# A change to a kernel

A Trainium2 kernel in raw Bass for eight cores. Each change is traced through the code before it is run; then its result is given, and at the end why.

## The inputs

From the reference program:

~~~python
D_MODEL = 1024
BATCH = 1
SEQ = 2048
DEPTH = 2
GRID_W = 64
CTX_LEN = 256
N_EVEN = (DEPTH + 1) // 2
N_ODD = DEPTH // 2
EPS = 1e-6
ROPE_BASE = 10000.0
RET_HEADS = 4
RET_DK = 128
RET_DV = 128
RET_QK_W = RET_HEADS * RET_DK
RET_W = RET_HEADS * RET_DV
RET_CHUNK = 128
POOL_GROUPS = 4
POOL_GC = 128
POOL_W = POOL_GROUPS * POOL_GC
POOL_WINDOWS = (2, 4, 8, 16)
EVEN_IN = 2 * RET_QK_W + 2 * RET_W + 2 * POOL_W
EVEN_OUT = RET_W + POOL_W
DIFF_HEADS = 8
DIFF_DH = 64
DIFF_DV = 2 * DIFF_DH
DIFF_QK_W = DIFF_HEADS * 2 * DIFF_DH
DIFF_W = DIFF_HEADS * DIFF_DV
ODD_IN = 2 * DIFF_QK_W + 2 * DIFF_W
Q_BLOCK = 128
kernel_name = "hybrid_retention_pool_diffattn_prefix_dit"
_drawn_inputs = setup_inputs
def setup_inputs(seed: int = 0) -> dict:
    key = jax.random.key(seed)
    ks = jax.random.split(key, 18)
    f32 = jnp.float32
    d = D_MODEL
    base_decay = jnp.log(-jnp.log1p(-(2.0 ** (-5.0 - jnp.arange(RET_HEADS, dtype=f32)))))
    return {
        "x": jax.random.normal(ks[0], (BATCH, SEQ, d), f32),
        "c": jax.random.normal(ks[1], (BATCH, d), f32),
        "ctx": jax.random.normal(ks[2], (BATCH, CTX_LEN, d), f32),
        "c_ctx": jax.random.normal(ks[3], (d,), f32),
        "ada_w": jax.random.normal(ks[4], (DEPTH, d, 3 * d), f32) * (0.5 * d ** -0.5),
        "ada_b": jax.random.normal(ks[5], (DEPTH, 3 * d), f32) * 0.01,
        "norm_pre": 1.0 + 0.05 * jax.random.normal(ks[6], (DEPTH, d), f32),
        "norm_post": 1.0 + 0.05 * jax.random.normal(ks[7], (DEPTH, d), f32),
        "ev_w_in": jax.random.normal(ks[8], (N_EVEN, d, EVEN_IN), f32) * d ** -0.5,
        "ev_w_out": jax.random.normal(ks[9], (N_EVEN, EVEN_OUT, d), f32) * EVEN_OUT ** -0.5,
        "ret_decay_logit": base_decay[None, None, :] + 0.05 * jax.random.normal(ks[10], (N_EVEN, 2, RET_HEADS), f32),
        "pool_w": jax.random.normal(ks[11], (N_EVEN, POOL_GROUPS, POOL_GC, POOL_GC), f32) * POOL_GC ** -0.5,
        "pool_scale": 1.0 + 0.1 * jax.random.normal(ks[12], (N_EVEN, POOL_W), f32),
        "od_w_in": jax.random.normal(ks[13], (N_ODD, d, ODD_IN), f32) * d ** -0.5,
        "od_w_out": jax.random.normal(ks[14], (N_ODD, DIFF_W, d), f32) * DIFF_W ** -0.5,
        "diff_lambda": 0.1 * jax.random.normal(ks[15], (N_ODD, 4, DIFF_DH), f32),
        "diff_subln": 1.0 + 0.05 * jax.random.normal(ks[16], (N_ODD, DIFF_DV), f32),
    }
def setup_inputs(seed=0):
    import zlib
    import numpy as np
    out = dict(_drawn_inputs(seed))
    spreads = {}
    factors = {'ada_b': 2.869, 'norm_post': 2.847, 'pool_scale': 3.073, 'diff_subln': 3.677}
    for name, (base, spread) in spreads.items():
        noise = np.random.default_rng([zlib.crc32(name.encode()), seed]).standard_normal(out[name].shape)
        drawn = base * np.exp(spread * noise) if base else spread * noise
        out[name] = __import__('jax').numpy.asarray(drawn.astype(out[name].dtype))
    for name, factor in factors.items():
        out[name] = (out[name] * factor).astype(out[name].dtype)
    return out
~~~

## The kernel

This version passes the check below. Parts that the changes do not touch are left out, as marked.

~~~python
import math
from contextlib import ExitStack
import numpy as np
import concourse.bass as bass
from concourse import mybir
F32 = mybir.dt.float32
F32R = mybir.dt.float32r
ALU = mybir.AluOpType
ACT = mybir.ActivationFunctionType
AX = mybir.AxisListType.X
P = 128
D = 1024
KC = D // P
# ... lines 14 to 36 left out
PASSES = [
# ... lines 38 to 47 left out
NP_ = len(PASSES)
# ... lines 49 to 108 left out
def build(nc, A, out):
# ... lines 110 to 112 left out
    qk0 = dram("qk0", (NT, P, D))
    vg0 = dram("vg0", (NT, P, D))
# ... lines 115 to 118 left out
    x1 = dram("x1", (T, D))
# ... lines 120 to 122 left out
    g1 = dram("g1", (OWN, D))
# ... lines 124 to 126 left out
    def weight_chunk(p, k):
        return w_in[p][0].rearrange("(k c) (m n) -> k c m n", c=P, n=D)[k, :, w_col[p], :]
    ctx = ExitStack()
    def sb(name, shape, dt=F32, at=ctx):
        return at.enter_context(nc.sbuf_tensor(name, shape, dt))
    def sem(name):
        return ctx.enter_context(nc.semaphore(name))
    with ctx:
# ... lines 135 to 142 left out
        gate_post = sb("gate_post", [P, 3, D])
# ... lines 144 to 171 left out
        ada = sb("ada", [P, ADA_SLOTS, 2 * D], at=setup_bufs)
# ... lines 173 to 177 left out
        whi[1] = sb("whi1", [P, KC, D], F32R, set1)
        wlo[1] = sb("wlo1", [P, KC, D], F32R, set1)
        mid = ExitStack()
        mid_start = nc.sbuf_bytes_remaining
        x_in = sb("x_in_s", [P, 2, D], at=mid)
        x_n = sb("x_n", [P, D], at=mid)
        x_sq_start = nc.sbuf_bytes_remaining
        x_sq = sb("x_sq", [P, D], at=mid)
        rope_in = sb("rope_in", [P, 2, 2 * P], at=mid)
        t_sin_start = nc.sbuf_bytes_remaining
        t_sin = sb("t_sin", [P, D], at=mid)
        yT_hi = sb("yT_hi", [P, KC, P], F32R, mid)
        yT_lo = sb("yT_lo", [P, KC, P], F32R, mid)
        idle_end = nc.sbuf_bytes_remaining
        w_raw = sb("w_raw", [P, W_SLOTS, D], at=mid)
        t_cos = sb("t_cos", [P, D], at=mid)
        kept_start = nc.sbuf_bytes_remaining
        y_out = sb("y_out", [P, 2, D], at=mid)
        a_start = nc.sbuf_bytes_remaining
        x_first = [part.bitcast(F32).rearrange("p k n -> p (k n)") for part in (yT_hi, yT_lo)]
        a_raw = sb("a_raw", [P, 2, KC, P], at=mid)
        a_hi, a_lo = [None, None], [None, None]
        for j in range(2):
            a_hi[j] = sb(f"a_hi{j}", [P, KC, P], F32R, mid)
            a_lo[j] = sb(f"a_lo{j}", [P, KC, P], F32R, mid)
            a_split = a_split if j else nc.sbuf_bytes_remaining
        mid_set0 = nc.sbuf_bytes_remaining
        set0 = ExitStack()
        whi[0] = sb("whi0", [P, KC, D], F32R, set0)
        wlo[0] = sb("wlo0", [P, KC, D], F32R, set0)
        mid_end = nc.sbuf_bytes_remaining
        set0.close()
        mid.close()
        ret = ExitStack()
        def skip_to(place, at):
            skipped = nc.sbuf_bytes_remaining - place
            assert skipped >= 0, "the buffers before it run into what is kept"
            if skipped:
                sb(f"kept_{place}", [P, skipped // 4], at=at)
        pg_in = sb("pg_in", [P, 2, D], at=ret)
        halo_in = sb("halo_in", [P, 2, P], at=ret)
        skip_to(x_sq_start, ret)
        back_in = sb("back_in", [P, 2, RH, P], at=ret)
        rel = sb("rel_s", [P, 4, P], at=ret)
        dec_rows = sb("dec_rows_s", [P, 2, P], at=ret)
        e_rel = sb("e_rel", [P, 2, RH, P], at=ret)
        q_dec = sb("q_dec", [P, 2, RH, P], at=ret)
        decay_mask = sb("decay_mask", [P, RH, P], at=ret)
        assert nc.sbuf_bytes_remaining >= idle_end, "the retention's tables are made while pass 2 runs"
        pool_own = sb("pool_own_s", [P, 3, PG, P], at=ret)
        pool_halo = sb("pool_halo_s", [P, 3, PG, 2, EDGE], at=ret)
        pool_w = sb("pool_w_s", [P, PG, P], at=ret)
        pool_scale = sb("pool_scale_s", [P, PG * P], at=ret)
        skip_to(kept_start + 4 * D, ret)
        qk_in = [sb("qk_in0", [P, D], at=ret), None]
        assert nc.sbuf_bytes_remaining == kept_start
        skip_to(mid_set0, ret)
        qk_in[1] = sb("qk_in1", [P, D], at=ret)
        vg_in = sb("vg_in", [P, 2, D], at=ret)
        fwd_state = sb("fwd_state", [P, 2, RH, P], at=ret)
        k_scaled = sb("k_scaled", [P, 2, RH, P], at=ret)
        qkT = sb("qkT", [P, 2, RH, P], at=ret)
        qT_dec = sb("qT_dec", [P, 2, 2, RH, P], at=ret)
        sc_masked = sb("sc_masked", [P, 2, RH, P], at=ret)
        head_sum = sb("head_sum", [P, RH], at=ret)
        head_mean = sb("head_mean", [P, RH], at=ret)
        o_cent = sb("o_cent", [P, RH, P], at=ret)
        o_sq = sb("o_sq", [P, RH, P], at=ret)
        head_var = sb("head_var", [P, RH], at=ret)
        head_var2 = sb("head_var2", [P, RH], at=ret)
        head_rstd = sb("head_rstd", [P, RH], at=ret)
        o_norm = sb("o_norm", [P, RH, P], at=ret)
        mix = sb("mix", [P, KC, P], at=ret)
        gate_scaled = sb("gate_scaled", [P, PG * P], at=ret)
        poolT = sb("poolT", [P, PG, P], at=ret)
        mixT_s = sb("mixT_s", [P, KC, P], at=ret)
        assert nc.sbuf_bytes_remaining >= mid_end, "retention runs past weight set 0"
        ret.close()
        set1.close()
        att = ExitStack()
        k_st = [None, None]
        prob = sb("prob", [P, 3, T], at=att)
        v_in = sb("v_in", [P, 2, NT, P], at=att)
        k_st[1] = sb("k_st1", [P, 2, T], F32R, att)
        g_in = sb("g_in", [P, 2, P], at=att)
# ... lines 263 to 269 stand in the diff
        den_part = sb("den_part", [P, 2], at=att)
        denom = sb("denom", [P, 2], at=att)
        lam_den = sb("lam_den", [P, 1], at=att)
        rden = sb("rden", [P, 2, 2], at=att)
        ratio = sb("ratio", [P, 2, 1], at=att)
        o_s = sb("o_s", [P, 2, P], at=att)
        o_sq1 = sb("o_sq1", [P, P], at=att)
        o_ss = sb("o_ss", [P, 2, 1], at=att)
# ... lines 278 to 283 stand in the diff
        skip_to(a_split, att)
        w_att = sb("w_att", [P, 2, D], at=att)
        assert nc.sbuf_bytes_remaining >= mid_set0, "attention runs into weight set 0"
        att.close()
        ps = ctx.enter_context(nc.psum_tensor("ps", [P, 8, HB], F32))
        y_ps = [ps[:, 2 * j:2 * j + 2, :] for j in range(2)]
        tp_ps = [ps[:, 4 + 2 * j:6 + 2 * j, :] for j in range(2)]
        s_const = sem("s_const")
        s_ada = [sem(f"s_ada{j}") for j in range(ADA_SLOTS)]
        s_ada_used = sem("s_ada_used")
        s_mod_rows = sem("s_mod_rows")
        s_mod_cols = sem("s_mod_cols")
        s_c_in = sem("s_c_in")
        s_c_rows = sem("s_c_rows")
        s_mod_in = [sem(f"s_mod_in{j}") for j in range(MOD_SLOTS)]
        s_mod = sem("s_mod")
        s_fin = sem("s_fin")
        s_diag = sem("s_diag")
        s_gate_ps = sem("s_gate_ps")
        s_gate = sem("s_gate")
        s_more = sem("s_more")
        s_set = sem("s_set")
        s_sete = sem("s_sete")
        s_stage = sem("s_stage")
        s_w_first = [sem(f"s_w_first{c}") for c in range(KC)]
        s_w_in = [sem(f"s_w_in{j}") for j in range(W_SLOTS)]
        s_own_a = [sem(f"s_own_a{j}") for j in range(QT)]
        s_own_x = [sem(f"s_own_x{j}") for j in range(QT)]
        s_w_hi = sem("s_w_hi")
        s_w_att_in = [sem(f"s_w_att_in{j}") for j in range(2)]
        s_w_lo_dve = sem("s_w_lo_dve")
        s_w_lo_pool = sem("s_w_lo_pool")
        s_a_in = [sem(f"s_a_in{j}") for j in range(2)]
        s_x_in = [sem(f"s_x_in{j}") for j in range(2)]
        s_x_first = [sem(f"s_x_first{j}") for j in range(2)]
        s_rope_in = [sem(f"s_rope_in{j}") for j in range(2)]
        s_ss = sem("s_ss")
        s_ms = sem("s_ms")
        s_rstd = sem("s_rstd")
        s_xn = sem("s_xn")
        s_xT = sem("s_xT")
        s_mo = sem("s_mo")
        s_hi = sem("s_hi")
        s_split = sem("s_split")
        s_mm = sem("s_mm")
        s_tsin = sem("s_tsin")
        s_y = sem("s_y")
        s_y2 = sem("s_y2")
        s_yTp = sem("s_yTp")
        s_yTh = sem("s_yTh")
        s_yTs = sem("s_yTs")
        s_st = [sem(f"s_st{j}") for j in range(2)]
        s_hst = [sem(f"s_hst{j}") for j in range(2)]
        s_yst = sem("s_yst")
        s_ss2 = sem("s_ss2")
        s_ms2 = sem("s_ms2")
        s_rstd2 = sem("s_rstd2")
        s_res = sem("s_res")
        block = ctx.enter_context(nc.Block())
        def is_norm(q):
            return q["src"] == "norm"
        def is_load(q):
            return q["src"] == "load"
        def is_rope(q):
            return q["post"] == "rope"
# ... lines 349 to 352 left out
        def keeps_T(q):
# ... lines 354 to 360 left out
        def chunks_loaded(p, i, j):
            if p + 1 >= NP_ - 1:
# ... lines 363 to 366 left out
            if i >= KC:
                return [(p + 2, c) for c in range(W_SLOTS)] if j == 1 and p + 2 < NP_ - 1 and short(p + 1) else []
            return [(p + 1, i)] if j == 1 else []
        def chunks_split(p, i, j):
            if p + 1 >= NP_ - 1:
# ... lines 372 to 375 left out
        def split_on_dve(p, c):
            return c % 2 == 0 if p == 0 else short(p - 1) and p < NP_ - 1
# ... lines 378 to 385 left out
        def is_own(p):
            return p < NP_ and bool(PASSES[p].get("own"))
        def base(p, want=lambda q: True):
            return tiles_before(p, want)
        def yT_stored(n):
            return 32 * min(n, NT) + 64 * max(n - NT, 0)
# ... lines 392 to 398 left out
        def prepared(p):
            return p in (BACK + 1, NP_ - 1)
# ... lines 401 to 429 left out
        def act_setup(e):
# ... lines 431 to 445 left out
            e.activation(mod_rows[:, 0:D], mod_ps[:, 0:D], ACT.Copy).then_inc(s_mod_rows, 1)
# ... lines 447 to 466 left out
        def dve_setup(e):
# ... lines 468 to 496 left out
            e.tensor_copy(mod_rows[:, D:], mod_ps[:, D:]).then_inc(s_mod_rows, 1)
# ... lines 498 to 611 left out
        def sp_back_load(e, i, j):
            if i == 0 and j == 0:
                for s in s_st:
                    e.wait_ge(s, 8 * base(BACK, lambda r: not keeps_T(r)))
# ... lines 616 to 653 left out
        def wait_y_out_free(e, p, L, i, j, first):
            prev = PASSES[p] if not first else PASSES[p - 1] if p else None
            if prev is None:
                return
            if keeps_T(prev):
                e.wait_ge(s_yTp, base(p, keeps_T) + (0 if first else L - 1))
            else:
                e.wait_ge(s_st[j], 16 * (base(p, lambda q: not keeps_T(q)) // 2 + (0 if first else i)))
        def half(b):
            return slice(b * HB, (b + 1) * HB)
        def last_of_all(p, L):
            return (p, L) == (NP_ - 1, QT - 1)
        def act_reads(q):
            return q["post"] in ("gate", "silu")
        def wait_y_ps_free(e, p, L, j, first):
            prev = PASSES[p] if not first else PASSES[p - 1] if p else None
            if prev is None:
# ... lines 671 to 680 left out
        def early(p):
            return p < NP_ and is_load(PASSES[p]) and not is_resid(PASSES[p])
        def ahead(p):
            return 0 < p < NP_ and is_norm(PASSES[p])
# ... lines 685 to 690 left out
        def sp_load(e, p, L, i, j, first):
            q = PASSES[p]
            t0 = q["tiles"][0]
            if is_norm(q):
                if not first:
                    e.wait_ge(s_xn, base(p, is_norm) + L - 1)
                if ahead(p):
                    e.wait_ge(s_y, base(p) + j - 1)
                    e.wait_ge(s_st[j], 8 * base(p, lambda r: not keeps_T(r)))
# ... lines 700 to 711 left out
        def sp_x_first(e, p):
            for j in range(2):
                e.wait_ge(s_st[j], 16 * (base(p - 1, lambda r: not keeps_T(r)) // 2 + 1))
                e.dma_start(x_first[j], x1.rearrange("(t p) d -> t p d", p=P)[j]).then_inc(s_x_first[j], 16)
        def sp_late(e, p, L, i, j, first):
# ... lines 717 to 724 left out
            if is_resid(q) and p != NP_ - 1:
# ... lines 726 to 735 left out
        def sp_store(e, p, L, j):
            q = PASSES[p]
            if keeps_T(q):
                e.wait_ge(s_yTs, base(p, keeps_T) + L + 1)
                if q["name"] == "k1":
                    for x, part in enumerate((yT_hi, yT_lo)):
                        dst = kT1[:, :, x].rearrange("h d (t p) -> t d h p", p=P)[L]
                        e.dma_start(dst, part.bitcast(F32)[:, :, :]).then_inc(s_yst, 16)
                    return
                for dst, part in zip(qT1, (yT_hi, yT_lo)):
                    for x in range(2):
                        rows = dst[:, :, x].rearrange("h d (t p) -> t d h p", p=P)[L]
                        e.dma_start(rows, part.bitcast(F32)[:, :, :]).then_inc(s_yst, 16)
# ... lines 749 to 765 left out
            if dst is None:
# ... lines 767 to 771 left out
        def sp_pass(e, p):
# ... lines 773 to 780 left out
            def body(i, first, last):
                for j in range(2):
# ... lines 783 to 789 left out
                    elif not last:
                        sp_load(e, p, L + 2, i + 1, j, False)
                    if last and j == 1 and p == MOD_PASS - 1:
                        sp_conditionings(e)
                    if last and j == 0 and ahead(p + 1):
                        sp_x_first(e, p + 1)
                    if is_norm(q) and not (last and j == 1):
# ... lines 797 to 799 left out
                    if last and early(p + 1) and not is_own(p + 1):
# ... lines 801 to 803 left out
                    if not (last and j == 1):
# ... lines 805 to 809 left out
                    if p == BACK:
                        sp_ret_early(e, L)
                        if not (last and j == 1):
# ... lines 813 to 815 left out
            if p == NP_ - 2:
                sp_att_early(e, 1)
            pairs(p, body)
            if p == NP_ - 3:
# ... lines 820 to 851 left out
        def pool_main(e, p, L, i, j, first):
# ... lines 853 to 859 left out
            if is_resid(q):
# ... lines 861 to 866 left out
                if p == NP_ - 1:
# ... lines 868 to 871 left out
                cols = half(0) if last_of_all(p, L) else slice(0, D)
                e.tensor_tensor(y_out[:, j, cols], t_sin[:, cols], x_in[:, j, cols], ALU.add).then_inc(s_y, 1)
        def pool_pass(e, p):
            nt = PASSES[p]["tiles"][1]
            if p == NP_ - 1:
# ... lines 877 to 881 left out
            def body(i, first, last):
                for j in range(2):
                    if not last:
# ... lines 885 to 887 left out
                    if last and j == 1 and is_own(p + 1) and not is_own(p):
# ... lines 889 to 891 left out
                    if p == BACK and not (last and j == 1):
# ... lines 893 to 901 left out
        def act_square(e, p, i, j):
            x, loaded, count = x_tile(p, i, j)
            e.wait_ge(loaded, count)
            e.activation(x_sq[:, :], x, ACT.Square, scale=D ** -0.5, accum_out=ss[:, j])\
# ... lines 906 to 917 left out
        def act_hi(e, p, L, i, j):
            if is_norm(PASSES[p]):
                e.wait_ge(s_mo, base(p, is_norm) + L + 1)
            elif p == NP_ - 1:
# ... lines 922 to 929 left out
        def act_main(e, p, L, i, j, first):
            q = PASSES[p]
            y = y_ps[j].rearrange("p b n -> p (b n)")
            if L and keeps_T(q):
                act_yT(e, p, L - 1)
            if L == 0 and keeps_T(PASSES[p - 1]):
# ... lines 936 to 944 left out
            if is_resid(q):
                e.wait_ge(s_y, base(p) + L)
                e.wait_ge(s_mm, 2 + base(p) + L + 1)
                e.activation(t_cos[:, :], y, ACT.Square, scale=D ** -0.5, accum_out=ss2[:, j]).then_inc(s_ss2, 1)
        def act_yT(e, p, L):
            nT = base(p, keeps_T) + L
            ge(e, s_yst, yT_stored(nT))
            e.wait_ge(s_yTp, nT + 1)
            e.activation(yT_hi[:, :, :], tp_ps[1].rearrange("p b (k n) -> p (b k) n", n=P), ACT.Copy).then_inc(s_yTh, 1)
        def act_pass(e, p):
# ... lines 955 to 959 left out
            def body(i, first, last):
                for j in range(2):
# ... lines 962 to 969 left out
                    elif not (last and j == 1):
                        act_look(e, p, L + 1, i + j, 1 - j, not last)
# ... lines 972 to 975 left out
                    if last and ahead(p + 1):
# ... lines 977 to 999 left out
        def dve_mo(e, p, L, i, j, stream):
            q = PASSES[p]
            if is_norm(q):
# ... lines 1003 to 1008 left out
                for k in range(KC):
                    last = e.tensor_scalar(a_raw[:, j, k, :], xT[:, k, :], scale[:, l, k, stream:stream + 1],
                                           shift[:, l, k, stream:stream + 1], ALU.mult, ALU.add)
                last.then_inc(s_mo, 1)
# ... lines 1013 to 1015 left out
        def dve_main(e, p, L, i, j, first):
# ... lines 1017 to 1020 left out
            if is_rope(q):
# ... lines 1022 to 1025 left out
                c = rope_in[:, j, 0:hd].unsqueeze(1).to_broadcast([P, D // hd, hd])
# ... lines 1027 to 1031 left out
                for b in range(2):
                    sv = s[:, :, b, :].unsqueeze(1).to_broadcast([P, D // hd, 2, hd // 4])
                    last = e.tensor_tensor(tv[:, :, :, b, :], yv[:, :, :, 1 - b, :], sv, ALU.mult)
                last.then_inc(s_tsin, 1)
            if q["post"] in ("gate", "copy"):
                w = HB if q["post"] == "gate" else D
                wait_y_out_free(e, p, L, i, j, first)
                if q["post"] == "gate":
                    e.wait_ge(s_y2, base(p, act_reads) + L + 1)
                e.wait_ge(s_mm, 2 + base(p) + L + 1)
                e.tensor_copy(y_out[:, j, 0:w], y[:, 0:w]).then_inc(s_y, 1)
            if q["post"] == "silu":
                wait_y_out_free(e, p, L, i, j, first)
                e.wait_ge(s_y2, base(p, act_reads) + L + 1)
                e.tensor_tensor(y_out[:, j, :].rearrange("p (h d) -> p h d", d=P),
                                t_cos.rearrange("p (h d) -> p h d", d=P),
                                subln[:, 1:2, :].to_broadcast([P, AH, P]), ALU.mult).then_inc(s_y, 1)
            if is_resid(q):
                g = 2 if q["layer"] else 0 if first else 1
                e.wait_ge(s_y, base(p) + L)
                nr = base(p, is_resid) + L
                e.wait_ge(s_rstd2, nr + 1)
                if last_of_all(p, L):
                    for b in range(2):
                        e.scalar_tensor_tensor(out=t_sin[:, half(b)], in0=y[:, half(b)], scalar=rstd2[:, j],
                                               in1=gate_post[:, g, half(b)], op0=ALU.mult, op1=ALU.mult).then_inc(s_res, 1)
                    e.wait_ge(s_own_x[j], 16)
                    e.wait_ge(s_res, nr + 2)
                    e.tensor_tensor(y_out[:, j, half(1)], t_sin[:, half(1)], x_in[:, j, half(1)], ALU.add)\
                        .then_inc(s_res, 1)
                    return
                e.scalar_tensor_tensor(out=t_sin[:, :], in0=y, scalar=rstd2[:, j], in1=gate_post[:, g, :],
                                       op0=ALU.mult, op1=ALU.mult).then_inc(s_res, 1)
        def dve_yT(e, p, L):
            nT = base(p, keeps_T) + L
            ge(e, s_yst, yT_stored(nT))
            e.wait_ge(s_yTh, nT + 1)
            e.tensor_tensor(yT_lo[:, :, :], tp_ps[1].rearrange("p b (k n) -> p (b k) n", n=P), yT_hi[:, :, :],
                            ALU.subtract).then_inc(s_yTs, 1)
        def dve_pass(e, p):
            if p == 3:
                e.wait_ge(s_gate, len(GATES))
            if p == 0:
                dve_mo(e, 0, 0, 0, 0, 0)
                first_lo(e, 0)
                dve_lo(e, 0, 0, 0)
                for c in range(2, KC, 2):
                    first_lo(e, c)
                    if c == 2:
                        dve_mo(e, 0, 1, 0, 1, 0)
            elif not early(p) and not ahead(p) and not prepared(p):
                dve_look(e, p, 0, 0, 0, 0)
            def body(i, first, last):
                for j in range(2):
                    L = 2 * i + j
                    if short(p) and j == 1:
                        for c in chunks_split(p, i, j):
                            weights_lo(e, p + 1, c)
                    if p == 0 and L == 0:
                        dve_lo(e, 0, 1, 1)
                    elif p == BACK + 1 and L == 0:
                        pass
                    elif not (last and j == 1):
                        dve_look(e, p, L + 1, i + j, 1 - j, 0 if first and j == 0 else 1)
                    elif early(p + 1) or ahead(p + 1):
                        dve_look(e, p + 1, 0, 0, 0, 0)
                    if p == BACK and not (first and j == 0):
                        dve_back(e, L - 1, 1 - j)
                    if short(p) and j == 0:
                        for c in chunks_split(p, i, j):
                            weights_lo(e, p + 1, c)
                    if p == MOD_PASS:
# ... lines 1104 to 1111 stand in the diff
                        dve_yT(e, p - 1, PASSES[p - 1]["tiles"][1] - 1)
                    dve_main(e, p, L, i, j, first)
            if p == BACK:
                e.wait_ge(s_xn, base(p, is_norm))
                e.memset(x_sq[:, 0:HB], 0.0).then_inc(s_b_S, 1)
            pairs(p, body)
        def pe_xT(e, p, L):
            nn = base(p, is_norm) + L
            ge(e, s_mo, nn)
            e.wait_ge(s_xn, nn + 1)
            xT = tp_ps[0].rearrange("p b (k n) -> p (b k) n", n=P)
            for k in range(KC):
                last = e.transpose(xT[:, k, :], x_n[:, k * P:(k + 1) * P], ident[:, :])
            last.then_inc(s_xT, 1)
        def pe_yT(e, p, L, j):
            nT = base(p, keeps_T) + L
            ge(e, s_yTs, nT)
            e.wait_ge(s_y, base(p) + L + 1)
            y = tp_ps[1].rearrange("p b (k n) -> p (b k) n", n=P)
            for k in range(KC):
                last = e.transpose(y[:, k, :], y_out[:, j, k * P:(k + 1) * P], ident[:, :])
            last.then_inc(s_yTp, 1)
        def pe_tile(e, p, L, j, first, last_tile):
            q = PASSES[p]
            wait_y_ps_free(e, p, L, j, first)
            e.wait_ge(s_split, 2 + base(p) + L + 1)
            hi, lo = whi[p % 2], wlo[p % 2]
            for k in range(KC):
                if p == 0 and L == 0:
                    e.wait_ge(*weights_done(0, k))
                for a, w in ((a_hi[j], hi), (a_hi[j], lo), (a_lo[j], hi)):
                    for b in range(2):
                        mm = e.matmul(y_ps[j][:, b, :], a[:, k, :], w[:, k, b * HB:(b + 1) * HB],
                                      start=(k == 0 and a is a_hi[j] and w is hi),
                                      stop=(k == KC - 1 and a is a_lo[j]))
                if k == 5 and L and keeps_T(q):
                    pe_yT(e, p, L - 1, 1 - j)
                if k == 5 and L == 0 and keeps_T(PASSES[p - 1]):
                    pe_yT(e, p - 1, PASSES[p - 1]["tiles"][1] - 1, 1)
                if k == (3 if ahead(p) and L == 1 else 1) and is_norm(q) and not last_tile:
                    pe_xT(e, p, L + 1)
                if k == 1 and last_tile and ahead(p + 1):
                    pe_xT(e, p + 1, 0)
                if k == 3 and p == MOD_PASS + 1 and L == 0:
                    pe_gate(e, 2)
                if k == 1 and p == BACK + 1 and L == 0:
                    turn_mix_ret(e, NT - 2)
                if k == 6 and p == BACK + 1 and L == 0:
                    turn_mix_ret(e, NT - 1)
                    stage_left(e)
                if k == 5 and p == NP_ - 1 and L == 0:
                    pe_att_end(e)
                    stage_left(e)
                if k == 3 and p == BACK and not (first and j == 0):
                    pe_back(e, L - 1, 1 - j)
            mm.then_inc(s_mm, 1)
            if prepared(p) and L == 0:
                stage_over(e, 2 if p == BACK + 1 else 4)
        def pe_pass(e, p):
            nt = PASSES[p]["tiles"][1]
            if p:
                e.wait_ge(*weights_done(p, KC - 1))
            def body(i, first, last):
                for j in range(2):
                    pe_tile(e, p, 2 * i + j, j, first, last and j == 1)
# ... lines 1177 to 1181 left out
        s_rv = sem("s_rv")
# ... lines 1183 to 1254 left out
        def dve_ret_early(e, L):
# ... lines 1256 to 1259 left out
            e.tensor_tensor(e_rel[:, 1], e_rel[:, 1], rel[:, 3:4, :].to_broadcast([P, RH, P]), ALU.mult).then_inc(s_rv, 1)
            e.wait_ge(s_rv, 1)
            e.tensor_tensor(decay_mask[:, :, :], decay_mask[:, :, :], e_rel[:, 1], ALU.add).then_inc(s_rv, 1)
# ... lines 1263 to 1498 left out
        s_S = sem("s_S")
        s_mx = sem("s_mx")
# ... lines 1501 to 1507 left out
        s_Te = sem("s_Te")
        s_pv = sem("s_pv")
        s_o1 = sem("s_o1")
        s_osq = sem("s_osq")
        s_oms = sem("s_oms")
        s_ors = sem("s_ors")
        s_og = sem("s_og")
        S_ps = ps[:, 0:5, :].rearrange("p b n -> p (b n)")
        T_ps = [ps[:, 5 + b, :].rearrange("p (k n) -> p k n", n=P) for b in range(2)]
        O_ps = ps[:, 7, 0:P]
        KPH = 2
        KS = T // KPH
        s_k0_in = [sem(f"s_k0_in{c}") for c in range(KPH)]
        v_in_s = v_in.rearrange("p a t d -> p a (t d)").rearrange("p a (s c) -> p a s c", c=NT * P // QT)
        kT1_s = kT1.rearrange("h (m d) x t -> h (d x) m t", m=2)
        qT1_s = [part.rearrange("h (m d) x (t n) -> h t (d x) m n", m=2, n=P) for part in qT1]
        v1_s = v1.rearrange("h p t d -> h p (t d)").rearrange("h p (s c) -> h s p c", c=NT * P // QT)
        g1_s = g1.rearrange("(t p) (h d) -> h t p d", p=P, d=P)
        def head_tile(u):
            return u // QT, u % QT
        def place(w, g):
            return NTO * w + (0 if w == NU else TORD[g])
        def bank(w, g):
            return 0 if w == NU else TORD[g] % 2
        def parity(h):
            return h & 1
        def units(body):
            for u in range(NU + 2):
                body(u, u % 2)
        def sp_att_q(e, u):
            h, t = head_tile(u)
            slot = u % Q_SLOTS
            for x, part in enumerate(qT1_s):
                e.dma_start(q_st[slot].bitcast(F32)[:, x], part[h, t]).then_inc(s_q_in[slot], 16)
        def sp_att_k(e, h):
            for c in range(KPH):
                cols = slice(c * KS, (c + 1) * KS)
                e.dma_start(k_st[parity(h)].bitcast(F32)[:, :, cols], kT1_s[h, :, :, cols])\
                    .then_inc(s_k_in[parity(h)] if h else s_k0_in[c], 16)
        def last_chunk(u):
            return u - 4 if 4 <= u < 4 + KC else None
        def sp_att_weights(e, u):
            c = last_chunk(u + 1)
            if c is not None:
                if c >= 2:
                    e.wait_ge(*weights_done(NP_ - 1, c - 2))
                e.dma_start(w_att[:, c % 2, :], weight_chunk(NP_ - 1, c)).then_inc(s_w_att_in[c % 2], 16)
        def act_att_weights(e, u):
            c = last_chunk(u)
            if c is not None:
                e.wait_ge(s_w_att_in[c % 2], 16 * (c // 2 + 1))
                e.activation(whi[0][:, c, :], w_att[:, c % 2, :], ACT.Copy).then_inc(s_w_hi, 1)
        def pool_att_weights(e, u):
            c = last_chunk(u)
            if c is not None:
                e.wait_ge(s_w_hi, KC * (NP_ - 1) + c + 1)
                e.tensor_tensor(wlo[0][:, c, :], w_att[:, c % 2, :], whi[0][:, c, :], ALU.subtract)\
                    .then_inc(weights_done(NP_ - 1, c)[0], 1)
        def sp_att_early_k(e):
            e.wait_ge(s_yst, yT_stored(base(6, keeps_T)))
            e.wait_ge(s_xT, base(8, is_norm))
            e.wait_ge(s_tsin, base(8, is_rope))
            sp_att_k(e, 0)
        def sp_att_early(e, t):
            e.wait_ge(s_yst, yT_stored(base(6, keeps_T) + t + 1))
# ... lines 1573 to 1581 stand in the diff
                    e.dma_start(v_in_s[:, parity(h), s], v1_s[h, s]).then_inc(s_v_in[parity(h)], 16)
            v(0)
            sp_stored(e, NP_ - 1)
            sp_att_k(e, 1)
            def body(u, j):
                if has(u, 1, NU - 1) and j == 0:
                    e.wait_ge(s_S, 2 * NMAX * u)
                    for x in range(QT):
                        if u + QT + x < NU:
                            sp_att_q(e, u + QT + x)
                sp_att_weights(e, u)
                if has(u, 1, NU - 1) and j == 0:
                    v(u // QT)
                    if u // QT + 1 < AH:
                        sp_att_k(e, u // QT + 1)
                if u < NU:
                    h, t = head_tile(u)
                    if has(u, 2, NU):
                        e.wait_ge(s_og, u - 1)
                    e.dma_start(g_in[:, j, :], g1_s[h, t]).then_inc(s_g_in[j], 16)
            units(body)
        def pool_att(e):
            def ratios(u, j):
                e.wait_ge(s_exp, NPART * (2 * u + 2))
                e.tensor_tensor(den_part[:, :], sums[:, j, :, 0], sums[:, j, :, 1], ALU.add).then_inc(s_c, 1)
                e.wait_ge(s_c, 5 * u + 1)
                e.tensor_tensor(denom[:, :], den_part[:, :], sums[:, j, :, 2], ALU.add).then_inc(s_c, 1)
                e.wait_ge(s_c, 5 * u + 2)
                e.tensor_tensor(rden[:, j, :], denom[:, :], minus_one[:, :], ALU.pow).then_inc(s_c, 1)
                e.tensor_tensor(lam_den[:, :], denom[:, 0:1], neg_lam[:, 0:1], ALU.mult).then_inc(s_c, 1)
                e.wait_ge(s_c, 5 * u + 4)
                e.tensor_tensor(ratio[:, j, :], lam_den[:, :], rden[:, j, 1:2], ALU.mult).then_inc(s_c, 1)
            def body(u, j):
                if has(u, 1, NU + 1):
                    ratios(u - 1, 1 - j)
                    e.wait_ge(s_c, 5 * u)
                    e.tensor_tensor(prob[:, 2, CUT:], prob[:, 2, CUT:], ratio[:, 1 - j, :].to_broadcast([P, T - CUT]),
                                    ALU.mult).then_inc(s_scaled, 1)
                    e.wait_ge(s_scaled, u)
                    e.tensor_tensor(prob[:, 1 - j, CUT:], prob[:, 2, CUT:], prob[:, 1 - j, CUT:], ALU.add)\
                        .then_inc(s_comb_p, 1)
                if has(u, 2, NU + 2):
                    e.wait_ge(s_osq, u - 1)
                    e.tensor_tensor(o_ms[:, j], o_ss[:, j], eps_col[:, 0:1], ALU.add).then_inc(s_oms, 1)
                    e.wait_ge(s_oms, u - 1)
                    e.tensor_tensor(o_rstd[:, j], o_ms[:, j], minus_half[:, 0:1], ALU.pow).then_inc(s_ors, 1)
                pool_att_weights(e, u)
            units(body)
        def turn(e, w, j, g):
            x = place(w, g)
            if g == 0:
                e.wait_ge(s_comb, w + 1)
            if g == 3:
                e.wait_ge(s_comb_p, w + 1)
            if g == "o":
                if has(w, 1, NU + 1):
                    e.wait_ge(s_og, w)
                else:
                    e.wait_ge(s_rv, 3)
            ge(e, s_Te, x - 1)
            dst = T_ps[bank(w, g)]
            if g == "o":
                t = e.transpose(dst[:, 0, :], o_gated[:, 1 - j, :], ident[:, :])
            else:
                for b, kt in enumerate(GROUPS[g]):
# ... lines 1647 to 1650 left out
        def pe_att(e):
# ... lines 1652 to 1654 left out
                    e.wait_ge(s_q_in[u % Q_SLOTS], 32 * (u // Q_SLOTS + 1))
                    if h:
                        e.wait_ge(s_k_in[parity(h)], 16 * KPH * ((h + 1) // 2))
                for c, (a, b) in enumerate(S_COLS):
                    if u == 0 and m == 0 and c in (0, 2):
                        e.wait_ge(s_y2, base(7, act_reads) + c // 2 + 1)
                    if u == 0 and m == 0:
                        for part in range(a // KS, (b + KS - 1) // KS):
                            e.wait_ge(s_k0_in[part], 16)
                    if c in between:
                        between[c]()
                    if c in (0, 2, 3):
                        ge(e, s_exp, NPART * (2 * u + m - 1) + (0, 0, 1, 2)[c] + 1 if has(u, 1, NU) or m else 0)
                    out_ = S_ps[:, a:b]
                    q, k = q_st[u % Q_SLOTS], k_st[parity(h)]
                    e.matmul(out_, q[:, 0, m, :], k[:, m, a:b], start=True, stop=False)
                    mm = e.matmul(out_, q[:, 1, m, :], k[:, m, a:b], start=False, stop=True)
                    if c != 3:
                        mm.then_inc(s_S, 1)
            def times_v(w, j, g):
                h, _ = head_tile(w)
                if g == 0:
                    e.wait_ge(s_v_in[parity(h)], 16 * QT * (h // 2 + 1))
                    ge(e, s_o1, w)
                e.wait_ge(s_Te, NTO * w + TORD[g] + 1)
                for b, kt in enumerate(GROUPS[g]):
                    mm = e.matmul(O_ps, probT[:, PT_SLOT[g], b, :], v_in[:, parity(h), kt, :],
                                  start=(kt == 0), stop=(kt == NT - 1))
                mm.then_inc(s_pv, 1)
            def body(u, j):
                old, new = has(u, 2, NU + 2), has(u, 1, NU + 1)
                def turn_3():
                    if old:
                        turn(e, u - 2, j, 3)
                def turn_4():
                    if old:
                        turn(e, u - 2, j, 4)
                def turn_0():
                    if new:
                        turn(e, u - 1, 1 - j, 0)
                if u < NU:
                    scores(u, j, 0, {2: turn_3})
                else:
                    turn_3()
                turn_4()
                if old:
                    turn(e, u - 2, j, "o")
                    for g in (2, 3, 4):
                        times_v(u - 2, j, g)
                if u < NU:
                    scores(u, j, 1, {3: turn_0})
                else:
                    turn_0()
                if new:
                    turn(e, u - 1, 1 - j, 1)
                    turn(e, u - 1, 1 - j, 2)
                    times_v(u - 1, 1 - j, 0)
                    times_v(u - 1, 1 - j, 1)
            units(body)
        def act_att(e):
            def leave(w, j, g):
                x = place(w, g)
                src = T_ps[bank(w, g)]
                if g == "o":
                    h, t = head_tile(max(w - 1, 0))
# ... lines 1720 to 1725 stand in the diff
                e.activation(probT[:, PT_SLOT[g], 0:n, :], src[:, 0:n, :], ACT.Copy).then_inc(s_Te, 1)
            def exps(u, j, m):
                if m == 0 and has(u, 2, NU):
                    e.wait_ge(s_T, place(u - 2, 4) + 1)
                if m == 1:
                    ge(e, s_comb, u)
                    ge(e, s_comb_p, u)
                e.wait_ge(s_nb, 2 * u + m + 1)
                dst = prob[:, j if m == 0 else 2, :]
                for c, (a, b) in enumerate(PARTS):
                    e.activation(dst[:, a:b], S_ps[:, a:b], ACT.Exp, bias=nbias[:, j, m:m + 1],
                                 accum_out=sums[:, j, m, c:c + 1]).then_inc(s_exp, 1)
            def body(u, j):
                if has(u, 1, NU + 1):
                    exps(u - 1, 1 - j, 1)
                if has(u, 2, NU + 2):
                    for g in (2, 3, 4, "o"):
                        leave(u - 2, j, g)
                if u == NU + 1:
                    act_hi(e, NP_ - 1, 0, 0, 0)
                act_att_weights(e, u)
                if u < NU:
                    exps(u, j, 0)
                if has(u, 1, NU + 1):
                    leave(u - 1, 1 - j, 0)
                if has(u, 2, NU + 2):
                    e.wait_ge(s_o1, u - 1)
                    e.activation(o_sq1[:, :], o_s[:, j, :], ACT.Square, scale=P ** -0.5, accum_out=o_ss[:, j])\
                        .then_inc(s_osq, 1)
                if has(u, 1, NU + 1):
                    leave(u - 1, 1 - j, 1)
            units(body)
            leave(NU, 0, "o")
        def dve_att(e):
            def maxima(u, m):
                for c in range(NMAX):
                    a, b = MAX_PARTS[c]
                    e.wait_ge(s_S, NMAX * (2 * u + m) + c + 1)
                    e.tensor_reduce(amax[:, m, c:c + 1], S_ps[:, a:b], AX.X, ALU.max).then_inc(s_mx, 1)
            def bias(u, j, m):
                e.wait_ge(s_mx, NMAX * (2 * u + m + 1))
                e.tensor_reduce(nbias[:, j, m:m + 1], amax[:, m, :], AX.X, ALU.max, negate=True)\
                    .then_inc(s_nb, 1)
            def body(u, j):
                if u < NU:
                    maxima(u, 0)
                    bias(u, j, 0)
                if has(u, 1, NU + 1):
                    e.wait_ge(s_c, 5 * u)
                    e.scalar_tensor_tensor(out=prob[:, 1 - j, 0:CUT], in0=prob[:, 2, 0:CUT], scalar=ratio[:, 1 - j, :],
                                           in1=prob[:, 1 - j, 0:CUT], op0=ALU.mult, op1=ALU.add).then_inc(s_comb, 1)
                if u == NU + 1:
                    dve_look(e, NP_ - 1, 0, 0, 0, 0)
                if has(u, 2, NU + 2):
                    e.wait_ge(s_pv, NG * (u - 1))
                    e.tensor_scalar(o_s[:, j, :], O_ps, rden[:, j, 0:1], None, ALU.mult).then_inc(s_o1, 1)
# ... lines 1782 to 1787 stand in the diff
                    e.wait_ge(s_ors, u - 1)
                    e.scalar_tensor_tensor(out=o_gated[:, j, :], in0=o_s[:, j, :], scalar=o_rstd[:, j],
                                           in1=g_in[:, j, :], op0=ALU.mult, op1=ALU.mult).then_inc(s_og, 1)
            units(body)
        def sp_stored(e, p):
            for j, s in enumerate(s_st):
                halves = QT - 1 - j if p == NP_ else 0
                e.wait_ge(s, 8 * base(p, lambda r: not keeps_T(r)) + 16 * halves)
            if base(p, keeps_T):
                e.wait_ge(s_yst, yT_stored(base(p, keeps_T)))
        @block.sync
        def _(e):
            sp_setup(e)
            for p in range(3):
                sp_pass(e, p)
            stage_over(e, 1)
            sp_ret(e)
            stage_over(e, 2)
            for p in range(3, 8):
                sp_pass(e, p)
            stage_over(e, 3)
            sp_att(e)
            stage_over(e, 4)
            sp_pass(e, 8)
            sp_stored(e, 9)
        @block.scalar
        def _(e):
            act_setup(e)
            for p in range(3):
                act_pass(e, p)
            stage_end(e, 1)
            act_ret(e)
            stage_end(e, 2)
            for p in range(3, 8):
                act_pass(e, p)
            e.activation(exp_start[:, :], zero_col[:, :], ACT.Exp)
            stage_end(e, 3)
            act_att(e)
            stage_end(e, 4)
            act_pass(e, 8)
        @block.tensor
        def _(e):
            pe_setup(e)
            for p in range(3):
                pe_pass(e, p)
            stage_left(e)
            pe_ret(e)
            for p in range(3, 8):
                pe_pass(e, p)
            stage_left(e)
            pe_att(e)
            pe_pass(e, 8)
        @block.vector
        def _(e):
            dve_setup(e)
            for p in range(3):
                dve_pass(e, p)
            stage_end(e, 1)
            dve_ret(e)
            stage_end(e, 2)
            for p in range(3, 8):
                dve_pass(e, p)
            stage_end(e, 3)
            dve_att(e)
# ... lines 1852 to 1869 left out
def laid_out(inputs):
# ... lines 1871 to 1878 left out
    a["ada_w0"] = np.ascontiguousarray(np.asarray(inputs["ada_w"])[0, :, :2 * D])
# ... lines 1880 to 1883 left out
    first = CTX + core * OWN
    rows = np.arange(first, first + OWN, dtype=np.uint32).reshape(QT, P)
    return {"own_rows": np.ascontiguousarray(rows.T), "rope1_own": rope1[first // P:first // P + QT] * np.float32(ASCALE)}
def kernel(**inputs):
# ... lines 1888 to 1895 left out
    out = nc.dram_tensor("out_0", (OWN, D), F32, kind="ExternalOutput").ap()
# ... lines 1897 to 1899 left out
~~~

## The check

Each version is built for the chip and then run in the instruction-level simulator with its race detector on. The run must end, and the outputs must be finite and agree with the reference within bounds. A version can fail by a data race, a semaphore race, a deadlock, NaN or inf, wrong values, a read of memory that it has not written, or a refusal by the build. The simulator fills memory that was never written with NaN and refuses most reads of bytes that still belong to an earlier tile.

## Change 1, to the kernel above

~~~diff
--- before.py
+++ after.py
@@ -263,7 +263,6 @@
         assert nc.sbuf_bytes_remaining == mid_start
         k_st[0] = sb("k_st0", [P, 2, T], F32R, att)
         assert nc.sbuf_bytes_remaining >= t_sin_start, "the first head's k comes in while pass 6 and pass 7 run"
-        probT = sb("probT", [P, 3, 4, P], at=att)
         amax = sb("amax", [P, 2, 4], at=att)
         nbias = sb("nbias", [P, 2, 2], at=att)
         sums = sb("sums", [P, 2, 2, 3], at=att)
@@ -278,6 +277,8 @@
         o_ms = sb("o_ms", [P, 2, 1], at=att)
         o_rstd = sb("o_rstd", [P, 2, 1], at=att)
         o_gated = sb("o_gated", [P, 2, P], at=att)
+        assert nc.sbuf_bytes_remaining >= t_sin_start - 4 * D, "the first unit's numbers are made while the last q is stored"
+        probT = sb("probT", [P, 3, 4, P], at=att)
         skip_to(idle_end, att)
         q_st = [sb(f"q_st{x}", [P, 2, 2, P], F32R, att) for x in range(Q_SLOTS)]
         assert nc.sbuf_bytes_remaining >= kept_start + 4 * D, "the first two heads' q come into w_raw while pass 7 runs"
@@ -1104,8 +1105,6 @@
                         dve_mod(e, L)
                     if p == BACK:
                         dve_ret_early(e, L)
-                    if p == NP_ - 2 and L == 1:
-                        dve_att_early(e)
                     if L and keeps_T(PASSES[p]):
                         dve_yT(e, p, L - 1)
                     if L == 0 and keeps_T(PASSES[p - 1]):
@@ -1573,9 +1572,6 @@
             e.wait_ge(*weights_done(NP_ - 2, KC - 1))
             for u in range(t, Q_SLOTS, QT):
                 sp_att_q(e, u)
-        def dve_att_early(e):
-            e.wait_ge(s_yst, yT_stored(base(8, keeps_T)))
-            e.memset(o_gated[:, 1, :], 0.0).then_inc(s_rv, 1)
         def sp_att(e):
             def v(h):
                 for s in range(QT):
@@ -1720,6 +1716,8 @@
                     e.wait_ge(s_T, x + 1)
                     e.activation(a_raw[:, t, h, :], src[:, 0, :], ACT.Copy).then_inc(s_Te, 1)
                     return
+                if x == 0:
+                    e.wait_ge(s_yst, yT_stored(base(8, keeps_T)))
                 ge(e, s_pv, NG * w + (-1, 0, -2, 1, 2)[g])
                 e.wait_ge(s_T, x + 1)
                 n = len(GROUPS[g])
@@ -1782,6 +1780,8 @@
                 if u < NU:
                     maxima(u, 1)
                     bias(u, j, 1)
+                if u == 0:
+                    e.memset(o_gated[:, 1, :], 0.0).then_inc(s_rv, 1)
                 if has(u, 2, NU + 2):
                     e.wait_ge(s_g_in[j], 8 * (u - j))
                     ge(e, s_T, place(u - 3, "o") + 1)
~~~

### Trace

1. Hunks in order.
 - `probT` ([P,3,4,P], 6144 bytes) moves from before the small attention buffers to after `o_gated`, with a new assert against `t_sin_start - 4 * D`.
 - The call `dve_att_early(e)` in pass 7, L == 1, goes.
 - Its definition goes: a wait on `s_yst` and the memset of `o_gated[:, 1, :]` with an increment of `s_rv`.
 - `leave` on ScalarE gains a wait on `s_yst` when x == 0.
 - `dve_att` at u == 0 gains the memset, incrementing `s_rv`.

2. Space. `mid` holds x_in 8192, x_n 4096, x_sq 4096 and rope_in 2048, which is 18432 bytes before `t_sin_start`. `k_st[0]` is 2*2304*4 = 18432 with T = 2304, so it ends exactly there. From there t_sin spans bytes 0-4096, yT_hi 4096-8192, yT_lo 8192-12288, then `idle_end`. The small buffers hold o_s 1024, o_sq1 512, o_gated 1024, plus eleven entries of at most 48 bytes. Their unpadded total is 2724, and with 64 bytes for each small entry it is 3264. Both are below 4096, so the new assert holds. probT then ends near 8868-9408, below 12288, so `skip_to(idle_end, att)` still has a positive gap and q_st keeps its address.

3. Which old data do the small buffers now cover? Only t_sin. Pass 6 (rope) writes it on VectorE; the consumer's rope lines on Pool are partly left out, but the last pass-6 tile is published through `s_y`. PE in pass 7, L == 0, runs `pe_yT(e, p - 1, ...)`, which waits `s_y, base(p) + L + 1` for that tile. Pass 7 has the silu branch, which uses t_cos and no t_sin.

4. Could amax be written before t_sin is free? `maxima(0, 0)` waits `s_S` from `pe_att`, and PE reaches that only after the pass-7 transposes. So the first writes to amax and nbias follow the t_sin consumer. sums follows `s_nb`, den_part follows `s_exp`, and o_s follows `s_pv`. All hang from the same chain; the body of stage_end is left out and is not needed.

5. probT covers the tail of t_sin, yT_hi and some of yT_lo. Those yT bytes are read by the q store DMAs, whose completion is `s_yst`. Is the new wait ahead of the first probT write? ScalarE at u = 0 does only exps(0,0,0); at u = 1 it does exps(0,0,1), exps(1,1,0), then leave(0,0,0). PE's turns go 0,1,2 of unit 0 at u = 1, then 3,4,"o" at u = 2. TORD is left out, but `place(NU)` uses 0 for its lone turn and the `s_Te` chain needs values rising in issue order, so g = 0 has x = 0. The wait precedes that write, and later leaves follow it in the same queue. The "o" branch returns before the new line, but it writes a_raw, not probT.

6. Is the count full? `yT_stored(base(8, keeps_T))` with 18 k tiles and 2 q tiles is 32*18 + 64*2 = 704. k1 issues 2 DMAs of 16 per tile, q1 four. 704 is every increment, and the Trainium skill's DMA page says only the full count means the transfers have finished. Can it hang? SP's `sp_att_early(e, 1)` in pass 7 waits base(6)+2, the same total, before SP leaves that pass; no store depends on ScalarE's u = 1 work. ScalarE's yT_hi write and VectorE's yT_lo write precede those stores through `s_yTs`.

7. The memset. `s_rv` gets its third increment later on the same VectorE stream; turn "o" for w = 0 waits `s_rv, 3` at PE u = 2. VectorE issues the memset after bias(0,0,1), which needs only scores of u = 0. No cycle arises. Its target is o_gated slot 1; the transpose for w = 0, j = 0 reads `o_gated[:, 1 - j, :]`, slot 1, so the zeros are there. The next write of slot 1 is at u = 3, behind `ge(e, s_T, place(u - 3, "o") + 1)`, place(0,"o"), so after PE read them. Its neighbours, the nbias reduction and maxima(1,0), share no bytes with it. An fp32 memset in SBUF on VectorE is legal.

8. The other end: pass 8 writes t_sin, which now holds o_gated. The last transpose of o_gated is in `pe_att_end(e)` at k == 5 of tile 0. VectorE waits `s_rstd2`, which follows ScalarE's Square after `s_mm` for tile 0, incremented on the k = 7 matmul. The TensorE page says matmuls complete in program order, so the transpose has read. The earlier users on Pool and ScalarE lead to that through `s_ors`, `s_osq` and `s_og`.

9. Weighing: no fault found. The riskiest new access is the first probT write over yT_hi/yT_lo while q stores may read them; `e.wait_ge(s_yst, yT_stored(base(8, keeps_T)))` closes it. What remains open is in omitted lines: TORD and other uses of `s_rv`. The forecast is a pass.

Verdict before the run: it passes the check (chance of passing: 92 in 100).

### Result

The version passed the check. It also gave the right result on a Trainium2 chip.

## Why change 1 passed

A near version failed with a data race:

~~~text
RaceCondition: Single-core race (core 0)
WRITE(amax) without proper synchronization with prior op READ(yT_hi) that updates s_yst to 672, but this WRITE only waited on s_yst >= 640. The prior op is SDMA packets on HWDGE queue of SP (qSPDynamicHW) engines 0,1,2,3,4,5,6,7,8,9,10,11,12,13,14,15 (#673 on engine 0).
Prior Instruction I-1346 :  SP DMACopy out=[dt.float32@qT1_hi_set+384:[[512, 128], [65536, 8], [1, 128]]] in=[dt.float32@yT_hi_set:[[1024, 128], [128, 8], [1, 128]]] queue=qSPDynamicHW mode=Copy oob_is_err=True cce_op=AluOpType.bypass single_packet=False ant_dge_precooked=True  update:S[s_yst]+=16
[cut]
~~~

From that version to this one:

~~~diff
--- before.py
+++ after.py
@@ -264,5 +264,4 @@
         k_st[0] = sb("k_st0", [P, 2, T], F32R, att)
         assert nc.sbuf_bytes_remaining >= t_sin_start, "the first head's k comes in while pass 6 and pass 7 run"
-        probT = sb("probT", [P, 3, 4, P], at=att)
         amax = sb("amax", [P, 2, 4], at=att)
         nbias = sb("nbias", [P, 2, 2], at=att)
@@ -279,4 +278,6 @@
         o_rstd = sb("o_rstd", [P, 2, 1], at=att)
         o_gated = sb("o_gated", [P, 2, P], at=att)
+        assert nc.sbuf_bytes_remaining >= t_sin_start - 4 * D, "the first unit's numbers are made while the last q is stored"
+        probT = sb("probT", [P, 3, 4, P], at=att)
         skip_to(idle_end, att)
         q_st = [sb(f"q_st{x}", [P, 2, 2, P], F32R, att) for x in range(Q_SLOTS)]
@@ -1716,4 +1717,6 @@
                     e.activation(a_raw[:, t, h, :], src[:, 0, :], ACT.Copy).then_inc(s_Te, 1)
                     return
+                if x == 0:
+                    e.wait_ge(s_yst, yT_stored(base(8, keeps_T)))
                 ge(e, s_pv, NG * w + (-1, 0, -2, 1, 2)[g])
                 e.wait_ge(s_T, x + 1)
@@ -1779,5 +1782,4 @@
                     bias(u, j, 1)
                 if u == 0:
-                    e.wait_ge(s_yst, yT_stored(base(8, keeps_T)))
                     e.memset(o_gated[:, 1, :], 0.0).then_inc(s_rv, 1)
                 if has(u, 2, NU + 2):
~~~

The risk is reuse of the bytes of `yT_hi` and `yT_lo` while the last q tile's stores still read them. From `t_sin_start`, `t_sin` spans bytes 0-4096, `yT_hi` 4096-8192 and `yT_lo` 8192-12288.

In the near version `probT` (6144 bytes) came first, so `amax` began at 6144, inside `yT_hi`. VectorE writes `amax` in `maxima(0, 0)`, but its `e.wait_ge(s_yst, yT_stored(base(8, keeps_T)))` stood after both maxima of unit 0. The newest count it had waited for was 640, which equals `yT_stored(19)`, the wait of `dve_yT` for the second q tile. The message's store brings `s_yst` to 672, as the second of that tile's four DMAs, and nothing ordered the write after it.

Here the small buffers end by about byte 3264, inside `t_sin`. The `s_y` wait in `pe_yT` and then `s_S` order their first writes after `t_sin`'s readers. Only `probT` reaches the yT bytes, and `if x == 0:` makes ScalarE wait for 704, all 18*32 + 2*64, before its first write.

In the kernel before the change, `dve_att_early` made VectorE wait for 704 during pass 7. The rule comes from the code and the message; the DMA page supports it, since only the full count means the transfer is done.

The trace in hindsight. Steps 2 to 6 decided it: step 2 places `amax` in `t_sin`, steps 3 and 4 order its first write, and steps 5 and 6 put the first `probT` write behind 704. Recounted: 18432 bytes before `t_sin`, 2724 for the small buffers, and 704 for the full `s_yst` count (44 stores of 16).

Step 3 rests on Pool's left-out rope lines, step 5 on the unprinted `TORD`, and step 8 on the left-out `pe_att_end`. The pass settles for the simulator that these orders hold; the correct chip result shows no harm in that run. The near version's fault on `amax` is absent here; whether it harms a chip is not shown.

To carry over. When buffers are reordered over memory that outgoing DMAs still read, compute which old buffer each new one covers, and check that the full-count wait precedes the first write to every one that overlaps, on the writing engine or through a chain.
